# A change to a kernel

A Trainium2 kernel in raw Bass. Each change is traced through the code before it is run; then its result is given, and at the end why.

## The inputs

From the reference program:

~~~python
D_MODEL = 1024
BATCH = 1
SEQ = 512
DEPTH = 1
CHUNK = 64
N_LEFT_CHUNKS = 8
BAND = (N_LEFT_CHUNKS + 1) * CHUNK
ATT_HEADS = 8
ATT_HEAD_DIM = 64
D_ATT = ATT_HEADS * ATT_HEAD_DIM
D_CONV = D_MODEL // 2
CONV_WIDTH = 3
MAX_REL = 128
N_REL = 2 * MAX_REL + 1
EPS = 1e-6
NEG_BIG = -1e30
IN_SIZES = (D_ATT, D_ATT, D_ATT, D_ATT, D_CONV, D_CONV, D_CONV, D_CONV, D_MODEL, D_MODEL)
IN_COLS = sum(IN_SIZES)
IN_SPLITS = tuple(int(s) for s in np.cumsum(IN_SIZES)[:-1])
DEPTH_2 = 2
HEAD_DIM = 128
N_HEADS_A = 4
A_WIDTH = N_HEADS_A * HEAD_DIM
IDX_HEADS = 8
IDX_DIM = 64
IDX_TOPK_MAX = 256
N_HEADS_B = 4
GLA_DK = 64
GLA_DV = 128
GLA_GATE_RANK = 16
GLA_TAU = 16.0
B_WIDTH = N_HEADS_B * GLA_DV
N_HEADS_C = 8
C_WIDTH = N_HEADS_C * HEAD_DIM
SB_QBLOCK = 128
ROPE_THETA = 500000.0
ROPE_FRACTION = 4
D_FF = 4 * D_MODEL
N_EVEN = (DEPTH_2 + 1) // 2
N_ODD = DEPTH_2 // 2
AB_PROJ = sum(AB_SIZES)
_drawn_inputs = setup_inputs
def setup_inputs(seed=0):
    out = dict(first_inputs(seed))
    for name, value in second_inputs(seed + 1).items():
        if name != "x":
            out[name + "_2"] = value
    return out
def setup_inputs(seed=0):
    import zlib
    import numpy as np
    out = dict(_drawn_inputs(seed))
    spreads = {}
    factors = {'rel_bias': 4.642,
     'conv_b': 4.54,
     'gq_a_2': 8.0,
     'gk_a_2': 8.0,
     'b_gate_2': 2.978,
     'g_gla_2': 6.639,
     'gq_c_2': 8.0,
     'gk_c_2': 8.0}
    for name, (base, spread) in spreads.items():
        noise = np.random.default_rng([zlib.crc32(name.encode()), seed]).standard_normal(out[name].shape)
        drawn = base * np.exp(spread * noise) if base else spread * noise
        out[name] = __import__('jax').numpy.asarray(drawn.astype(out[name].dtype))
    for name, factor in factors.items():
        out[name] = (out[name] * factor).astype(out[name].dtype)
    return out
~~~

## The kernel

This version passes the check below. Parts that the changes do not touch are left out, as marked.

~~~python
from contextlib import ExitStack
import numpy as np
import concourse.bass as bass
from concourse import mybir
P = 128
S = 512
D = 1024
KC = D // P
NT = S // P
TW = 256
CH = 64
NCH = S // CH
# ... lines 13 to 17 left out
F = mybir.dt.float32
R = mybir.dt.float32r
# ... lines 20 to 63 left out
class Tally:
    def __init__(self, eng, sem):
        self.eng, self.sem, self.done, self.k, self.i, self.per = eng, sem, 0, 0, None, 0
# ... lines 67 to 70 left out
        self.done, self.i, self.k = self.done + n * self.per, None, 0
    def step(self, ins):
        ins.then_inc(self.sem, 1)
        if self.i is None:
            self.done += 1
            self.eng.wait_ge(self.sem, self.done)
        else:
            self.k += 1
            self.eng.wait_ge(self.sem, self.i * self.per + (self.done + self.k))
def build(nc, xT, wst, par_d, wg_d, rb_d, small_d, mask_d, tab_d, tok_d, gain_d, out):
    with ExitStack() as ctx:
        def sb(name, shape, dt=F):
            return ctx.enter_context(nc.sbuf_tensor(name, shape, dt))
        def sem(name):
            return ctx.enter_context(nc.semaphore(name))
        raw = [sb(f"raw{s}", [P, KC, TW]) for s in range(2)]
        wh = [sb(f"wh{s}", [P, KC, TW], R) for s in range(2)]
        wl = [sb(f"wl{s}", [P, KC, TW], R) for s in range(2)]
# ... lines 89 to 93 left out
        mh, ml, oh, ol = ch, cl, nh, nl
        wide = sb("wide", [P, 16, S])
        tmp = sb("tmp", [P, 8, S])
# ... lines 97 to 114 left out
        ps = {b: ctx.enter_context(nc.psum_tensor(f"ps_{b}", [P, S], F))
              for b in ("G0", "G1", "C0", "C1", "C2", "AV", "ST", "SX")}
# ... lines 117 to 128 left out
        eps4, gain_qk = tokn[:, 0:4], tokn[:, 4:6]
        TOK = [tuple(tokn[:, 8 + 20 * n + 4 * j:12 + 20 * n + 4 * j] for j in range(5)) for n in range(2)]
        turn_c, turn_s = SbB[:, 0:256], SbB[:, 256:512]
        tok_tab, tok_gain = SbB[:, 512:768], SbB[:, 768:832]
        bfar = cols[:, 16:24]
        loaded, par_in = sem("loaded"), sem("par_in")
# ... lines 135 to 141 stand in the diff
        consts_set, dve_set = sem("consts_set"), sem("dve_set")
        pool_step = sem("pool_step")
        dve_step, act_step = sem("dve_step"), sem("act_step")
        tanh_set, v_set = sem("tanh_set"), sem("v_set")
        s_max, s_exp, s_rec, p_ready = sem("s_max"), sem("s_exp"), sem("s_rec"), sem("p_ready")
        cat_lo, y_lo, hid_sq, hid_hi, hid_lo = (sem(n) for n in ("cat_lo", "y_lo", "hid_sq", "hid_hi", "hid_lo"))
        h_final = sem("h_final")
        tok_in, turn_set = sem("tok_in"), sem("turn_set")
        q_sq, q_ms, q_y0, q_y, q_norm, q_rot, q_turn = (sem(n) for n in (
            "q_sq", "q_ms", "q_y0", "q_y", "q_norm", "q_rot", "q_turn"))
        third_hi, third_lo = sem("third_hi"), sem("third_lo")
        sq_whole, sq_low = sem("sq_whole"), sem("sq_low")
        sq_ready, sq_added, sq_used, acc_set = (sem(n) for n in ("sq_ready", "sq_added", "sq_used", "acc_set"))
        masks_set = sem("masks_set")
        r_set, carried = sem("r_set"), sem("carried")
        st_x, st_y, st_applied = sem("st_x"), sem("st_y"), sem("st_applied")
        n_f, n_hi, n_lo = sem("n_f"), sem("n_hi"), sem("n_lo")
        tables_in = sem("tables_in")
        rope_x, rope_c, rope_out, x_set = sem("rope_x"), sem("rope_c"), sem("rope_out"), sem("x_set")
        idx_acc = sem("idx_acc")
        g_log, g_scan, g_exp, g_prod, g_silu = (sem(n) for n in ("g_log", "g_scan", "g_exp", "g_prod", "g_silu"))
        sp_log, a_ready = sem("sp_log"), sem("a_ready")
        ob_lo = sem("ob_lo")
        stored = sem("stored")
        def passed(eng, sem_, n):
            eng.wait_ge(sem_, n + 1)
# ... lines 168 to 175 left out
        def book_scores(hd):
            for b, bank in enumerate(MIX[side(hd)]):
                book(bank, ("score", hd, b))
        def book_turns(hd):
            for b, bank in enumerate(MIX[side(hd)]):
# ... lines 181 to 188 left out
        for half in range(2):
            book(f"C{half}", ("v", half))
# ... lines 191 to 203 left out
        for p in range(2):
            book("SX", ("gate", p))
            for n in (range(17) if p == 0 else ()):
                book(f"C{n % 3}", ("idx", n))
            book("C0", ("turnk", p))
            if p == 0:
                for n in range(17, 19):
                    book(f"C{n % 3}", ("idx", n))
# ... lines 212 to 217 left out
            if p == 0:
                for n in range(19, 24):
                    book(f"C{n % 3}", ("idx", n))
# ... lines 221 to 244 left out
        def settled(eng, key):
            b, n = use[key]
            passed(eng, moved[b], n + 1)
        def stands(eng, st, k):
            passed(eng, moved[f"G{st.bank(k)}"], st.block_use(k) + 1)
        def ready(eng, key):
            b, n = use[key]
            passed(eng, done[b], n + 1)
        def release(ins, key):
            ins.then_inc(moved[use[key][0]], 1)
        def bank_of(key):
            return ps[use[key][0]]
# ... lines 257 to 261 left out
                    + [("norm", 3), ("norm", 4)]
                    + [("qk", n) for n in range(8, 24)] + [("norm", 5)]):
            STAT[key], SQ[key] = nst, nsq
            nst += 1
            nsq += {("norm", 2): 2 * KC, ("norm", 1): 0}.get(key, KC if key[0] == "norm" else 1)
        LO_OF = {0: 0, 2: 2, 3: 3, 4: 4, 5: 5}
# ... lines 268 to 273 stand in the diff
            return wide[:, n:n + 2, :].rearrange("p a n -> p (a n)").rearrange("p (t n) -> p t n", t=NT)
        block = ctx.enter_context(nc.Block())
        @block.sync
        def _(sp):
            def load(slot, tile):
# ... lines 279 to 297 stand in the diff
            with nc.allow_non_contiguous_dma(reason="eight words to each partition"):
                sp.dma_start(bfar, far).then_inc(loaded, 16)
            HALF = TILE0["join1"] // 2
            def pair(i):
# ... lines 302 to 308 stand in the diff
            passed(sp, done["C2"], mix_use(4, "C2", 0))
            sp.dma_start(wg[32:48, :], wg_d).then_inc(tables_in, 16)
            GLA_END = (TILE0["dsa"] + 1) // 2 + 1
            with sp.Fori(HALF + 1, GLA_END) as i:
                pair(i)
            passed(sp, done["AV"], mix_use(4, "AV", 0))
            sp.dma_start(tok_tab, tok_d).then_inc(tok_in, 16)
            sp.dma_start(tok_gain, gain_d.to_broadcast([P, 64])).then_inc(tok_in, 16)
            ready(sp, ("gout", 1, 1))
            sp.dma_start(small[:, C_SN:C_SN + P], mask_d).then_inc(tables_in, 16)
            with sp.Fori(GLA_END, N_TILES // 2) as i:
                pair(i)
            for k in range(KC):
                stands(sp, Step("ffn1", 3), 8 + k)
                sp.dma_start(out[k * P:(k + 1) * P, :], h[:, k, :]).then_inc(stored, 16)
            sp.wait_ge(stored, 16 * KC)
        @block.tensor
        def _(pe):
            mm = nc.tensor.matmul
            booked = {}
            def take(key):
                b, n = use[key]
                assert booked.get(b, 0) == n, (key, booked.get(b, 0), n)
                booked[b] = n + 1
                passed(pe, moved[b], n)
            def take_block(st, k):
                passed(pe, moved[f"G{st.bank(k)}"], st.block_use(k))
                return ps[f"G{st.bank(k)}"]
            def give_block(ins, st, k):
                ins.then_inc(done[f"G{st.bank(k)}"], 1)
            def need_tile(st, k):
                pe.wait_ge(w_lo, st.tile(k) + 1)
            def three(o, ah, al, bh, bl, first, last):
                mm(o, ah, bh, start=first, stop=False)
                mm(o, ah, bl, start=False, stop=False)
                return mm(o, al, bh, start=False, stop=last)
            def project(st, k, tile, col, xh, xl, chunks=range(KC), xoff=0, each=None, end=False):
                o = take_block(st, k)
                s = st.slot(tile)
                chunks = list(chunks)
                for c in chunks:
                    if each is not None:
                        each(c)
                    last = three(o[:], wh[s][:, c, col:col + P], wl[s][:, c, col:col + P],
                                 xh[:, c - xoff, :], xl[:, c - xoff, :], c == chunks[0], c == chunks[-1])
                give_block(last, st, k)
            def project_some(st, k, xh, xl, chunks, first, last):
                o = take_block(st, k) if first else ps[f"G{st.bank(k)}"]
                s, col = st.slot(k // 2), k % 2 * P
                for c in chunks:
                    ins = three(o[:], wh[s][:, c, col:col + P], wl[s][:, c, col:col + P], xh[:, c, :], xl[:, c, :],
                                first and c == chunks[0], last and c == chunks[-1])
                if last:
                    give_block(ins, st, k)
            def project_v(st, k, tile, half, xh=mh, xl=ml, each=None):
                o = take_block(st, k)
                s = st.slot(tile)
                for a in range(2):
                    t = 2 * half + a
                    for c in range(KC):
                        if each is not None:
                            each(KC * a + c)
                        last = three(o[:, a * TW:(a + 1) * TW], xh[:, c, t * P:(t + 1) * P],
                                     xl[:, c, t * P:(t + 1) * P], wh[s][:, c, :],
                                     wl[s][:, c, :], c == 0, c == KC - 1)
                give_block(last, st, k)
            def norm_stat(n):
                pe.wait_ge(sq_added, ADD_OF[n] + (2 * KC if n == 2 else KC))
                if n == 2:
                    take(("sum2",))
                    mm(ps["AV"][:], ones[:], acc[1], start=True, stop=True).then_inc(done["AV"], 1)
                    pe.sem_inc(sq_used, 1)
                if n:
                    pe.wait_ge(st_applied, STAT[("norm", n)])
                mm(ps["ST"][:], ones[:], acc[0], start=True, stop=True).then_inc(sq_used, 1)
            def token_scales(n, r, at):
                take(("rt", n))
                pe.wait_ge(r_set, at)
                for t in range(NT):
                    last = mm(bank_of(("rt", n))[:, t:t + 1], r[:, t * P:(t + 1) * P], ones[:, 0:1] if n == 0 else ident[:, 0:1], start=True, stop=True)
                last.then_inc(done[use[("rt", n)][0]], 1)
            def head_stat(key):
                q = SQ[key]
                pe.wait_ge(st_applied, STAT[key])
                if key[0] == "qk":
                    n = key[1] - 8
                    pe.wait_ge(sq_low, n + 1)
                    mm(ps["ST"][:], ones_r[:], sq_parts[n % 2][0], start=True, stop=False)
                    mm(ps["ST"][:], ones_r[:], sq_parts[n % 2][1], start=False, stop=True).then_inc(sq_used, 1)
                    return
                pe.wait_ge(sq_ready, q + 1)
                mm(ps["ST"][:], ones[:], sq[:, q % 2, :], start=True, stop=True).then_inc(sq_used, 1)
            def last_gla_stat():
                q = SQ[("gla", 1, 1)]
                take(("stat",))
                pe.wait_ge(sq_ready, q + 1)
                mm(bank_of(("stat",))[:], ones[:], sq[:, q % 2, :], start=True, stop=True).then_inc(sq_used, 1)
                pe.sem_inc(done[use[("stat",)][0]], 1)
            def scores(hd, q, k, rows):
                before = hd >= 12
                for b in range(3):
                    take(("score", hd, b))
                for t in range(NT):
                    w, b = (t + 1) * P, MIX[side(hd)][CBANK[t]]
                    last = mm(ps[b][:, COFF[t]:COFF[t] + w], q[rows, t * P:(t + 1) * P],
                              k[rows, 0:w], start=True, stop=not before)
                    if before:
                        last = mm(ps[b][:, COFF[t] + t * P:COFF[t] + w], ident_r[:], mask_r[:],
# ... lines 417 to 419 left out
            def turns(hd, need):
                for b in range(3):
                    take(("turn", hd, b))
# ... lines 423 to 430 left out
                    if j != 2:
                        last.then_inc(done[b], 1)
            for b in ps:
                pe.sem_inc(done[b], 1)
            pe.wait_ge(consts_set, 1)
# ... lines 436 to 477 stand in the diff
                    ins = three(ps[b][:], wh[0][:, c, col], wl[0][:, c, col], nh[:, c, :], nl[:, c, :], c == 0, c == KC - 1)
                    if c == KC - 1:
                        ins.then_inc(done[b], 1)
            need_tile(st, 3)
            for k in range(2, 4):
                project(st, k, 3, k % 2 * P, nh, nl)
            with pe.Fori(0, 2) as i:
                st = Step("gates", i)
                for k in range(4):
                    if k % 2 == 0:
                        need_tile(st, k // 2)
# ... lines 489 to 491 left out
            with pe.Fori(0, 4) as i:
                st = Step("mix1", i)
                qs, ks = tmp[:, 0, :], tmp[:, 1, :]
                def block_(k):
                    if k % 2 == 0:
                        need_tile(st, k // 2)
                    project(st, k, k // 2, k % 2 * P, nh, nl)
                def sc():
                    stands(pe, st, 0)
                    stands(pe, st, 1)
                    for a in range(2):
                        for b in MIX[a]:
                            passed(pe, moved[b], mix_use(i, b, 0))
                    for t in range(NT):
                        w = (t + 1) * P
                        for a in range(2):
                            rows, b = slice(64 * a, 64 * a + 64), MIX[a][CBANK[t]]
                            ins = mm(ps[b][:, COFF[t]:COFF[t] + w], qs[rows, t * P:(t + 1) * P], ks[rows, 0:w],
# ... lines 510 to 512 left out
                def tr(a):
                    for b in MIX[a]:
                        passed(pe, moved[b], mix_use(i, b, 1))
# ... lines 516 to 524 left out
                def av():
                    passed(pe, moved["AV"], mix_use(i, "AV", 2))
                    pe.wait_ge(v_set, i * 2 + 2)
                    for j in range(NT):
                        for a in range(2):
                            b = MIX[a][TBANK[j]]
                            passed(pe, moved[b], mix_use(i, b, 2))
                            ins = mm(ps["AV"][64 * a:64 * a + 64, j * P:S], tmp[:, 2, j * P + 64 * a:j * P + 64 * a + 64],
# ... lines 533 to 547 left out
            with pe.Fori(0, 2) as i:
                st = Step("join1", i)
                for t in range(2):
                    need_tile(st, t)
                    for c in range(2):
                        k = 4 * t + 2 * c
                        project(st, k, t, c * P, ch, cl, range(4, 8))
                        passed(pe, moved["AV"], mix_use(4, "AV", 0))
                        project(st, k + 1, t, c * P, ch, cl, range(0, 4))
            def out_projection(name, xh, xl, need, chunks=range(KC)):
                with pe.Fori(0, 2) as i:
                    st = Step(name, i)
                    for t in range(2):
                        need_tile(st, t)
# ... lines 562 to 565 left out
            def fed_by(n):
                def each(c):
                    if c == KC - 1:
                        norm_stat(n)
                    pe.wait_ge(n_lo, 8 * LO_OF[n] + c + 1)
                return each
            def perm(r, x):
                take(("perm", r))
                stands(pe, Step("index", 0), r)
                mm(ps["SX"][:], small[:, C_P:C_P + P], x, start=True, stop=True).then_inc(done["SX"], 1)
            st = Step("index", 0)
            for k in range(6):
                if k % 2 == 0:
                    need_tile(st, k // 2)
                project(st, k, k // 2, (k % 2) * P, mh, ml, each=fed_by(2) if k == 0 else None)
                if k == 1:
                    token_scales(2, fb[:, 1, :], 2)
                if k:
                    perm(k - 1, tmp[:, 2 + (k - 1) % 2, :])
            def index_score(n):
                t, hh = IDX[n]
                rows = slice(64 * (hh % 2), 64 * (hh % 2) + 64)
                take(("idx", n))
# ... lines 589 to 595 left out
            for p in range(2):
# ... lines 597 to 663 left out
                for a in range(2):
# ... lines 665 to 670 left out
                    for t in range(NT):
                        last = mm(o[:, t * P:(t + 1) * P], vg[:, t, a * P:(a + 1) * P],
                                  PT[:, a * S + t * P:a * S + (t + 1) * P], start=t == 0, stop=False,
                                  skip_group_check=True)
                    for c in range(1, NCH):
                        last = mm(o[:, c * CH:(c + 1) * CH],
                                  states[rows, (c - 1) * 256 + a * P:(c - 1) * 256 + (a + 1) * P],
                                  qe[rows, c * CH:(c + 1) * CH], start=False, stop=c == NCH - 1,
                                  skip_group_check=True)
# ... lines 680 to 826 left out
            def rest_of_output(name):
                for k in range(2, 8):
                    st = Step(name, k // 4)
                    if k % 2 == 0:
                        need_tile(st, k % 4 // 2)
                    if name == "outc" and k == 2:
                        take_block(st, k)
# ... lines 834 to 842 left out
            def mlp(name, n, hid0):
                def part(i, first=False):
                    st = Step(name, i)
                    for k in range(8):
                        if k % 2 == 0:
                            need_tile(st, k // 2)
                        project(st, k, k // 2, k % 2 * P, mh, ml, each=fed_by(n) if first and k == 0 else None)
                    def hidden(c):
                        pe.wait_ge(hid_lo, i * 8 + (hid0 + c + 1))
                    for k in range(8, 16):
                        if k % 2 == 0:
                            need_tile(st, k // 2)
                        project(st, k, k // 2, k % 2 * P, oh, ol, each=hidden if k == 8 else None)
                part(0, first=True)
                with pe.Fori(1, 3) as i:
# ... lines 858 to 869 left out
        def _(act):
            A = nc.scalar.activation
            chain = Tally(act, act_step)
            def split(st, k, kb=None):
                kb = 2 * k if kb is None else kb
                s = st.slot(k + 1)
                act.wait_ge(raw_full[s], st.tile_use(k + 1) * 16 + 16)
                passed(act, done["G1"], st.block_use(kb))
                A(wh[s][:], raw[s][:], ACT.Copy).then_inc(w_hi, 1)
            def ready_block(st, k):
                passed(act, done[f"G{st.bank(k)}"], st.block_use(k) + 1)
                return ps[f"G{st.bank(k)}"]
            def copy_out(dst, st, k, scale=1.0, src=lambda o: o[:]):
                o = ready_block(st, k)
                A(dst, src(o), ACT.Copy, scale=scale).then_inc(moved[f"G{st.bank(k)}"], 1)
# ... lines 885 to 890 left out
            def rsqrt(key, root=ROOT):
# ... lines 892 to 894 left out
                chain.step(A(y, y, ACT.Exp, scale=-0.5))
# ... lines 896 to 900 left out
            def feed(n, c, odd):
                if not isinstance(c, int):
                    act.sem_inc(carried, 1)
                A(chunk(mh, c), chunk(h, c), ACT.Copy, scale=col_at(GAIN[n], c)).then_inc(n_hi, 1)
                for a in range(2 if n == 2 else 1):
# ... lines 906 to 909 left out
                    A(sq[:, (SQ[("norm", n)] + b) % 2, :], chunk(h, c), ACT.Square,
                      scale=col_at(GAIN[1], c) if a else 1.0).then_inc(sq_ready, 1)
# ... lines 912 to 917 left out
            def turned_out(hh):
                for b, (lo, w) in enumerate(((0, 512), (512, 384), (896, 384))):
                    ready(act, ("turn", hh, b))
                    release(A(MIX_PT[side(hh)][:, lo:lo + w], bank_of(("turn", hh, b))[:, 0:w], ACT.Copy), ("turn", hh, b))
            def functions(table):
# ... lines 923 to 952 stand in the diff
                for c in chunks:
                    act.wait_ge(n_f, c + 1)
                    A(nh[:, c, :], tmp[:, c % 2, :], ACT.Copy).then_inc(n_hi, 1)
            def token_values(j, half, o):
                for a in range(2):
                    t = 2 * half + a
                    ins = A(wide[:, j:j + 4:2, t * P:(t + 1) * P],
# ... lines 960 to 969 stand in the diff
                token_values(12, half, ps[f"C{half}"]).then_inc(moved[f"C{half}"], 1)
                normalised(6 + half)
            passed(act, done["C1"], 1)
            s2 = st.slot(3)
            act.wait_ge(raw_full[s2], st.tile_use(3) * 16 + 16)
            A(wh[s2][:], raw[s2][:], ACT.Copy).then_inc(w_hi, 1)
            for n, (b, key) in enumerate(Z):
                ready(act, key)
                A(tmp[:, 5 + n, :], ps[b][:], ACT.Tanh, scale=0.5).then_inc(tanh_set, 1)
            s2 = st.slot(4)
            act.wait_ge(raw_full[s2], st.tile_use(4) * 16 + 16)
            A(wh[s2][:], raw[s2][:], ACT.Copy).then_inc(w_hi, 1)
# ... lines 982 to 984 left out
            with act.Fori(0, 2) as i:
# ... lines 986 to 991 left out
            with act.Fori(0, 4) as i:
# ... lines 993 to 1001 left out
                def turned(a):
                    for b, (lo, w) in zip(MIX[a], ((0, 512), (512, 384), (896, 384))):
                        passed(act, done[b], mix_use(i, b, 2))
                        A(MIX_PT[a][:, lo:lo + w], ps[b][:, 0:w], ACT.Copy).then_inc(moved[b], 1)
# ... lines 1006 to 1019 left out
            with act.Fori(0, 2) as i:
# ... lines 1021 to 1023 left out
            def out_projection(name, n):
# ... lines 1025 to 1032 left out
                if name == "out1":
                    with act.Fori(0, 2) as i:
# ... lines 1035 to 1047 left out
            def values_out(dst, st, k, half):
                o = ready_block(st, k)
                for a in range(2):
                    t = 2 * half + a
                    last = A(dst[:, a * TW:(a + 1) * TW], o[:, a * TW:(a + 1) * TW], ACT.Copy, scale=rt[:, t:t + 1])
                last.then_inc(moved[f"G{st.bank(k)}"], 1)
            def index_relu(n):
# ... lines 1055 to 1059 left out
                A(sq[:, n % 2, 0:w], bank_of(("idx", n))[:, 0:w], ACT.Relu, scale=0.125).then_inc(
# ... lines 1061 to 1063 left out
            for p in range(2):
# ... lines 1065 to 1073 left out
                chain.step(A(tmp[:, 3, :], tmp[:, 3, :], ACT.Exp, scale=-1.0))
                A(tmp[:, 3, :], tmp[:, 3, :], ACT.Ln, bias=1.0).then_inc(g_log, 1)
                for k in range(6):
# ... lines 1077 to 1081 left out
                    if k == 1:
                        act.wait_ge(g_scan, 3 * p + 1)
                        A(eb, tmp[:, 3, :], ACT.Exp, scale=1 / 16).then_inc(g_exp, 1)
                        act.wait_ge(g_scan, 3 * p + 2)
                        A(qm, tmp[:, 2, :], ACT.Exp, scale=1 / 16).then_inc(g_exp, 1)
                        A(km, tmp[:, 2, :], ACT.Exp, scale=-1 / 16).then_inc(g_exp, 1)
                        act.wait_ge(g_scan, 3 * p + 3)
                        A(kd, kd, ACT.Exp, scale=1 / 16).then_inc(g_exp, 1)
# ... lines 1090 to 1094 left out
                    elif k == 4:
                        ready(act, ("turnk", p))
                        A(Sb[:, 0:S], ps["C0"][:], ACT.Copy).then_inc(moved["C0"], 1)
# ... lines 1098 to 1104 left out
                        A(tmp[:, 5, :], Sb[:, 512:1024], ACT.Tanh, scale=0.5).then_inc(g_silu, 1)
# ... lines 1106 to 1115 left out
                A(PTB[:, 0:S], tmp[:, 4, :], ACT.Tanh, scale=0.5).then_inc(g_silu, 1)
# ... lines 1117 to 1119 left out
            def attention_group(name, g, hd, prev, qk0, soft):
# ... lines 1121 to 1181 left out
                if hd is None:
# ... lines 1183 to 1194 left out
                    A(wh[s][:, KC // 2:, :], raw[s][:, KC // 2:, :], ACT.Copy).then_inc(w_hi, 1)
# ... lines 1196 to 1259 left out
                if not soft and g == 3:
                    act.wait_ge(raw_full[s], so_.tile_use(1) * 16 + 16)
                    passed(act, done["G1"], so_.block_use(0))
                    A(wh[s][:, :KC // 2, :], raw[s][:, :KC // 2, :], ACT.Copy).then_inc(third_hi, 1)
# ... lines 1264 to 1268 left out
            def mlp(name, hid0, key, n):
                def part(i, first=False, last=False):
                    st = Step(name, i)
                    for k in range(8):
                        if k % 2 == 0:
                            split(st, k // 2)
                        if first and k == 0:
# ... lines 1276 to 1284 left out
                part(0, first=True)
                with act.Fori(1, 3) as i:
# ... lines 1287 to 1297 left out
        def _(pool):
# ... lines 1299 to 1303 left out
                    pool.wait_ge(sq_ready, j + (SQ[("norm", n)] + 1))
                    pool.wait_ge(sq_added, j + (ADD_OF[n] - (1 if n == 2 else 0)))
                    g.tensor_tensor(acc[a], acc[a], sq[:, (SQ[("norm", n)] + b) % 2, :], ALU.add).then_inc(sq_added, 1)
            def clear(n):
                pool.wait_ge(sq_used, STAT[("norm", n)])
# ... lines 1309 to 1314 stand in the diff
                pool.wait_ge(s_rec, rec_at)
                pool.sem_inc(pool_step, 1)
                for t in range(NT):
                    x = MIX_Sb[a][:, OFF[t]:OFF[t] + (t + 1) * P]
                    g.tensor_scalar(x, x, MIX_REC[a][:, t:t + 1], 1.0, ALU.mult, ALU.mult).then_inc(p_ready, 1)
            stands(pool, Step("values", 0), 2)
            stands(pool, Step("values", 0), 3)
            with pool.Fori(0, 4) as i:
                passed(pool, moved["AV"], mix_use(i, "AV", 0))
# ... lines 1324 to 1333 left out
            def out_squares(name, n):
                clear(n)
                with pool.Fori(0, 2) as i:
# ... lines 1337 to 1343 left out
            def split(st, k):
                s = st.slot(k + 1)
                pool.wait_ge(w_hi, st.tile(k + 1) + 1)
                pool.wait_ge(w_lo, st.tile(k + 1))
                for c in range(KC):
                    ins = g.tensor_tensor(wl[s][:, c, :], raw[s][:, c, :], wh[s][:, c, :].bitcast(F), ALU.subtract)
                ins.then_inc(w_lo, 1)
# ... lines 1351 to 1366 left out
            def turn_tables():
# ... lines 1368 to 1373 left out
                for a in range(2):
                    own, other = slice(16 * a, 16 * a + 16), slice(16 - 16 * a, 32 - 16 * a)
# ... lines 1376 to 1389 left out
            def mlp(name, hid0, n):
# ... lines 1391 to 1400 left out
                with pool.Fori(0, 3) as i:
# ... lines 1402 to 1404 left out
            for n in range(16):
# ... lines 1406 to 1413 left out
                g.tensor_tensor(lo, whole, hi.bitcast(F), ALU.subtract).then_inc(sq_low, 1)
            so_ = Step("outc", 0)
            s = so_.slot(1)
            for a, ready_ in enumerate((third_hi, w_hi)):
                pool.wait_ge(ready_, so_.tile(1) + 1 if a else 1)
                if a:
                    pool.wait_ge(w_lo, so_.tile(1))
                for c in range(a * KC // 2, (a + 1) * KC // 2):
                    ins = g.tensor_tensor(wl[s][:, c, :], raw[s][:, c, :], wh[s][:, c, :].bitcast(F), ALU.subtract)
                ins.then_inc(w_lo if a else third_lo, 1)
# ... lines 1424 to 1426 left out
        def _(dve):
# ... lines 1428 to 1430 left out
            def split(st, k, kb=None):
                s = st.slot(k + 1)
                dve.wait_ge(w_hi, st.tile(k + 1) + 1)
                v.tensor_tensor(wl[s][:], raw[s][:], wh[s][:].bitcast(F), ALU.subtract).then_inc(w_lo, 1)
            def split_part(st, k, a):
                s, x = st.slot(k + 1), slice(a * KC // 2, (a + 1) * KC // 2)
                dve.wait_ge(w_hi, st.tile(k + 1) + 1)
                ins = tt(wl[s][:, x, :], raw[s][:, x, :], wh[s][:, x, :].bitcast(F), ALU.subtract)
                if a:
                    ins.then_inc(w_lo, 1)
            def ready_block(st, k):
                passed(dve, done[f"G{st.bank(k)}"], st.block_use(k) + 1)
# ... lines 1443 to 1449 left out
            def parts(hi, lo, x, sem_):
                step(v.tensor_copy(hi, x))
                v.tensor_tensor(lo, x, hi.bitcast(F), ALU.subtract).then_inc(sem_, 1)
            stt, ts, tt = v.scalar_tensor_tensor, v.tensor_scalar, v.tensor_tensor
# ... lines 1454 to 1458 left out
            def mean_square(key, n, eps=None):
                dve.wait_ge(sq_used, STAT[key] + 1)
                if eps is None:
                    last = key == ("gla", 1, 1)
                    return ts(LAST_ROOT[2] if last else tmp[:, 7, :], (bank_of(("stat",)) if last else ps["ST"])[:],
# ... lines 1464 to 1476 left out
            def low(n, c):
                dve.wait_ge(n_hi, c + (8 * LO_OF[n] + 1))
                stt(out=chunk(ml, c), in0=chunk(h, c), scalar=col_at(GAIN[n], c), in1=chunk(mh, c).bitcast(F),
                    op0=ALU.mult, op1=ALU.subtract).then_inc(n_lo, 1)
# ... lines 1481 to 1486 left out
                v.reciprocal(MIX_REC[a], MIX_SUM[a]).then_inc(s_rec, 1)
            for b in ps:
                dve.sem_inc(moved[b], 1)
            step(v.memset(eps_c, EPS))
            step(v.memset(extra[:], 0.0))
# ... lines 1492 to 1505 stand in the diff
                    dve.wait_ge(sq_added, c)
                tt(acc[0], acc[0] if c > 1 else wide[:, 0, :], wide[:, c, :], ALU.add).then_inc(sq_added, 1)
# ... lines 1508 to 1527 stand in the diff
            moved_use(ts(rt, bank_of(("rt", 0))[:, 0:4], 1.0 / P, None, ALU.mult), ("rt", 0))
            def scaled(c):
                stt(out=tmp[:, c % 2, :], in0=h[:, c, :], scalar=par[:, G_NORM + c:G_NORM + c + 1], in1=tmp[:, 5, :],
                    op0=ALU.mult, op1=ALU.mult).then_inc(n_f, 1)
            scaled(0)
            scaled(1)
            for c in range(KC):
                dve.wait_ge(n_hi, KC + c + 1)
                tt(nl[:, c, :], tmp[:, c % 2, :], nh[:, c, :].bitcast(F), ALU.subtract).then_inc(n_lo, 1)
                if c < KC - 2:
# ... lines 1538 to 1543 stand in the diff
                moved_use(stt(out=wide[:, 2 * n + 9, :], in0=tmp[:, 5 + n, :], scalar=1.0,
                              in1=ps[b][:], op0=ALU.add, op1=ALU.mult), key)
            split(st, 3)
            for k in range(2, 4):
                dve.wait_ge(tanh_set, k + 1)
                moved_block(stt(out=wide[:, 2 * k + 9, :], in0=tmp[:, 5 + k % 2, :], scalar=1.0,
# ... lines 1550 to 1552 left out
            with dve.Fori(0, 2) as i:
# ... lines 1554 to 1556 left out
            with dve.Fori(0, 4) as i:
# ... lines 1558 to 1565 left out
                def biased(a):
# ... lines 1567 to 1571 left out
                    passed(dve, done[b0], mix_use(i, b0, 1))
# ... lines 1573 to 1576 left out
                    passed(dve, done[b1], mix_use(i, b1, 1))
# ... lines 1578 to 1580 left out
                    passed(dve, done[b2], mix_use(i, b2, 1))
# ... lines 1582 to 1584 left out
                    for b in MIX[a]:
                        passed(dve, moved[b], mix_use(i, b, 1))
# ... lines 1587 to 1593 left out
                moved_block(tt(up[:, 2:2 + S], o, tmp[:, 4, :], ALU.mult), st, 3)
# ... lines 1595 to 1599 left out
                moved_block(tt(conv, ready_block(st, 4), conv, ALU.mult), st, 4)
# ... lines 1601 to 1607 left out
                tt(dyn(cl, 4), fb[:, 1, :], dyn(ch, 4).bitcast(F), ALU.subtract).then_inc(cat_lo, 1)
                split(st, 3)
                passed(dve, done["AV"], mix_use(i, "AV", 3))
# ... lines 1611 to 1613 left out
                step(tt(dyn(cl, 0), fb[:, 0, :], dyn(ch, 0).bitcast(F), ALU.subtract))
                dve.sem_inc(moved["AV"], 1)
            chain.end(4)
            with dve.Fori(0, 2) as i:
                st = Step("join1", i)
                chain.loop(i, 8)
                for t in range(2):
                    for c in range(2):
# ... lines 1622 to 1634 left out
                        step(tt(fb[:, 0, :], fb[:, 0, :], fb[:, 1, :], ALU.add))
                        step(ts(at(nh, 0), fb[:, 0, :], 0.5, None, ALU.mult))
                        stt(out=at(nl, 0), in0=fb[:, 0, :], scalar=0.5, in1=at(nh, 0).bitcast(F), op0=ALU.mult,
                            op1=ALU.subtract).then_inc(y_lo, 1)
                        dve.wait_ge(y_lo, i * 4 + (n + 1))
            chain.end(2)
            def residual(name, n):
                def part(i, whole=True):
                    st = Step(name, i)
                    for t in range(2):
                        if name == "outc" and t and not whole:
                            dve.wait_ge(w_lo, st.tile(2))
                        if t or whole:
                            split(st, t)
                        for c in range(2):
                            k = 2 * t + c
                            hk = chunk(h, i * 4 + k)
                            if name == "outc" and k == 2 and not whole:
                                ready(dve, ("third",))
                                moved_use(tt(hk, hk, bank_of(("third",))[:], ALU.add), ("third",))
# ... lines 1655 to 1766 left out
            for p in range(2):
# ... lines 1768 to 1773 left out
                tt(tmp[:, 2, :].rearrange("p (c t) -> p c t", t=CH), cum,
                   cum[:, :, 31:32].to_broadcast([P, NCH, CH]), ALU.subtract).then_inc(g_scan, 1)
                if p:
                    settled(dve, ("turnk", 0))
                tt(wide[:, 12, :].rearrange("p (c t) -> p c t", t=CH), cum[:, :, 63:64].to_broadcast([P, NCH, CH]),
                   cum, ALU.subtract).then_inc(g_scan, 1)
# ... lines 1780 to 1837 left out
            def attention_group(name, g, hd, prev, qk0, soft):
# ... lines 1839 to 1860 left out
                def rotated(k):
# ... lines 1862 to 1872 left out
                    tt(x[:, :, 0:32], a.rearrange("p (r j) -> p r j", r=4), bb, ALU.add).then_inc(q_rot, 1)
# ... lines 1874 to 1911 left out
                if hd is None:
                    weights(prev, False)
                    weights(prev + 1, last=prev)
                    if soft:
                        dve.wait_ge(w_lo, TILE0["outab"] + 1)
# ... lines 1917 to 1979 left out
            def mlp(name, hid0, key, n):
                def part(i, first=False, last=False):
                    st = Step(name, i)
                    for k in range(8):
# ... lines 1984 to 1991 left out
                        tt(ol[:, k, :], tmp[:, 2 + k % 2, :], oh[:, k, :].bitcast(F), ALU.subtract).then_inc(hid_lo, 1)
# ... lines 1993 to 2066 left out
def rotary(head):
    rot = head // 4
    half = rot // 2
# ... lines 2070 to 2110 left out
~~~

## The check

Each version is built for the chip and then run in the instruction-level simulator with its race detector on. The run must end, and the outputs must be finite and agree with the reference within bounds. A version can fail by a data race, a semaphore race, a deadlock, NaN or inf, wrong values, a read of memory that it has not written, or a refusal by the build. The simulator fills memory that was never written with NaN and refuses most reads of bytes that still belong to an earlier tile. The race detector takes semaphore waits and drains, with what follows from them, as order. Queue order serves between TensorE's matmuls and transposes, except in the row-tile case below; on another engine it does not order a compute instruction's write after an earlier compute instruction's read, whatever the distance. It also counts as data races, when nothing orders them, two engines on one PSUM bank and 32-partition quadrant, reads included; two matmuls from different row tiles of one tiling mode into one bank and quadrant; and two Pool instructions in which different Q7 cores both read or both write the same 16 partitions, the cores being counted from each operand's start partition. A wait on an engine's compute instruction covers its earlier compute instructions. Most reads of SBUF or PSUM bytes last written under another tensor's name are refused, padding included.

## Change 1, to the kernel above

~~~diff
--- before.py
+++ after.py
@@ -135,7 +135,9 @@
         h_in = [sem(f"h_in{k}") for k in range(KC)]
         raw_full = [sem(f"raw_full{s}") for s in range(2)]
         raw_half = [sem(f"raw_half{s}") for s in range(2)]
-        half_hi, half_lo = sem("half_hi"), sem("half_lo")
+        second_in = [sem(f"second_in{c}") for c in range(KC)]
+        part_hi, part_lo, part_used = sem("part_hi"), sem("part_lo"), sem("part_used")
+        third_tile_hi, third_tile_lo = sem("third_tile_hi"), sem("third_tile_lo")
         w_hi, w_lo = sem("w_hi"), sem("w_lo")
         done = {b: sem(f"done_{b}") for b in ps}
         moved = {b: sem(f"moved_{b}") for b in ps}
@@ -268,6 +270,9 @@
         ADD_OF = {0: 0, 2: 8, 3: 24, 4: 32, 5: 40}
         GAIN = [par[:, b:b + KC] for b in (G_NORM, G_FINAL)] + [gain2] + [par[:, b:b + KC] for b in (G_FFN0, G_MIX1, G_FFN1)]
         tabI = (tabs[:, 2, :], tabs[:, 3, :])
+        LAG = 2
+        PARTS = [(s, k - LAG * s) for k in range(KC + LAG) for s in range(2) if 0 <= k - LAG * s < KC]
+        PART_AT = {x: n + 1 for n, x in enumerate(x for x in PARTS if x[1] < KC - 1)}
         HALVES = (((0, 0, 384), (1, 384, 384)), ((2, 768, 512),))
         def values_of(g):
             n = 3 if g % 2 else 12
@@ -279,19 +284,22 @@
                 sp.dma_start(raw[slot][:].rearrange("p k n -> p (k n)"),
                              wst[tile].rearrange("a p n -> (a p) n") if not isinstance(tile, int)
                              else wst[tile]).then_inc(raw_full[slot], 16)
-            def load_half(s, a):
-                sem_ = raw_full[s] if a else raw_half[s]
+            def load_half(a):
                 w = KC * TW // 2
-                sp.dma_start(raw[s][:, a * KC // 2:(a + 1) * KC // 2, :].rearrange("p k n -> p (k n)"),
-                             wst[s][:, a * w:(a + 1) * w]).then_inc(sem_, 16)
-            load_half(0, 0)
+                sp.dma_start(raw[0][:, a * KC // 2:(a + 1) * KC // 2, :].rearrange("p k n -> p (k n)"),
+                             wst[2][:, a * w:(a + 1) * w]).then_inc(raw_full[0] if a else raw_half[0], 16)
             sp.dma_start(par[:], par_d).then_inc(par_in, 16)
-            for k in range(KC):
-                if k == 2:
-                    load_half(0, 1)
-                sp.dma_start(h[:, k, :], xT[k * P:(k + 1) * P, :]).then_inc(h_in[k], 16)
-            load_half(1, 0)
-            load_half(1, 1)
+            for s, c in PARTS:
+                sem_ = raw_full[s] if c == KC - 1 else (second_in if s else h_in)[c]
+                sp.dma_start(raw[s][:, c, :], wst[s][:, c * TW:(c + 1) * TW]).then_inc(sem_, 16)
+                if not s:
+                    sp.dma_start(h[:, c, :], xT[c * P:(c + 1) * P, :]).then_inc(h_in[c], 16)
+            sp.wait_ge(part_lo, PART_AT[0, KC // 2 - 1])
+            load_half(0)
+            sp.wait_ge(w_lo, 1)
+            load_half(1)
+            sp.wait_ge(w_lo, 2)
+            load(1, 3)
             sp.dma_start(small[:], small_d).then_inc(loaded, 16)
             sp.dma_start(bias, rb_d.rearrange("h p n -> p h n")).then_inc(loaded, 16)
             far = rb_d[:, P - 1:P, 0:1].rearrange("h a b -> (a b) h").to_broadcast([P, 8])
@@ -302,7 +310,7 @@
                 for s in range(2):
                     sp.wait_ge(w_lo, i * 2 + (s - 1))
                     load(s, bass.ds(i * 2 + s, 1))
-            with sp.Fori(1, HALF + 1) as i:
+            with sp.Fori(2, HALF + 1) as i:
                 pair(i)
             sp.wait_ge(s_max, 32)
             sp.dma_start(tabs[:, 2:4, :], tab_d.rearrange("a p n -> p a n")).then_inc(tables_in, 16)
@@ -436,42 +444,38 @@
             for _ in range(14):
                 mm(ps["ST"][:, 0:P], ones[:], ones[:], start=True, stop=True)
             st = Step("values", 0)
-            o = [take_block(st, k) for k in range(2)]
-            for c in range(KC):
-                if c == 0:
-                    pe.wait_ge(half_lo, 1)
-                if c == KC // 2:
-                    need_tile(st, 0)
+            for half in range(2):
+                take(("v", half))
+            o = [[take_block(st, k) for k in range(2)], [bank_of(("v", half)) for half in range(2)]]
+            for s, c in PARTS:
+                if s == 0 and c == KC - 1:
+                    norm_stat(0)
+                if c == KC - 1:
+                    need_tile(st, s)
+                else:
+                    pe.wait_ge(part_lo, PART_AT[s, c])
                 pe.wait_ge(n_lo, c + 1)
                 for t in range(NT):
                     x, w = slice(t * P, (t + 1) * P), slice(t % 2 * TW, (t % 2 + 1) * TW)
-                    first = c == 0 and t % 2 == 0
-                    mm(o[t // 2][:, w], mh[:, c, x], wh[0][:, c, :], start=first, stop=False, skip_group_check=True)
-                    mm(o[t // 2][:, w], mh[:, c, x], wl[0][:, c, :], start=False, stop=False, skip_group_check=True)
-                    ins = mm(o[t // 2][:, w], ml[:, c, x], wh[0][:, c, :], start=False, stop=c == KC - 1,
-                             skip_group_check=True)
+                    first, b = c == 0 and t % 2 == 0, o[s][t // 2]
+                    mm(b[:, w], mh[:, c, x], wh[s][:, c, :], start=first, stop=False, skip_group_check=True)
+                    mm(b[:, w], mh[:, c, x], wl[s][:, c, :], start=False, stop=False, skip_group_check=True)
+                    ins = mm(b[:, w], ml[:, c, x], wh[s][:, c, :], start=False, stop=c == KC - 1, skip_group_check=True)
                     if c == KC - 1 and t % 2:
-                        give_block(ins, st, t // 2)
-            for half in range(2):
-                take(("v", half))
-                o = bank_of(("v", half))
-                for a in range(2):
-                    t = 2 * half + a
-                    for c in range(KC):
-                        if half == a == 0 and c == 0:
-                            pe.wait_ge(half_lo, 2)
-                        if half == a == 0 and c == KC // 2:
-                            norm_stat(0)
-                            need_tile(st, 1)
-                        if half == 1 and a == 0 and c == 2:
-                            token_scales(0, tmp[:, 5, :], 1)
-                        ins = three(o[:, a * TW:(a + 1) * TW], mh[:, c, t * P:(t + 1) * P], ml[:, c, t * P:(t + 1) * P],
-                                    wh[1][:, c, :], wl[1][:, c, :], c == 0, c == KC - 1)
-                ins.then_inc(done[f"C{half}"], 1)
-            need_tile(st, 2)
+                        if s:
+                            ins.then_inc(done[f"C{t // 2}"], 1)
+                        else:
+                            give_block(ins, st, t // 2)
+                if s == 0 and c == KC // 2 - 1:
+                    ins.then_inc(part_used, 1)
+            token_scales(0, tmp[:, 5, :], 1)
             for b, key in Z:
                 take(key)
             for c in range(KC):
+                if c == 0:
+                    pe.wait_ge(third_tile_lo, 1)
+                if c == KC // 2:
+                    need_tile(st, 2)
                 pe.wait_ge(n_lo, KC + c + 1)
                 for k, (b, key) in enumerate(Z):
                     col = slice(k * P, (k + 1) * P)
@@ -923,30 +927,37 @@
                 nc.scalar.preload_act_table_set(table)
             LOG, TANH = "natural_log_exp_and_others", "exp_and_others"
             functions(LOG)
-            def first_half(s):
-                act.wait_ge(raw_half[s], 16)
-                A(wh[s][:, 0:KC // 2, :], raw[s][:, 0:KC // 2, :], ACT.Copy).then_inc(half_hi, 1)
-            def second_half(s):
-                act.wait_ge(raw_full[s], 16)
-                A(wh[s][:, KC // 2:KC, :], raw[s][:, KC // 2:KC, :], ACT.Copy).then_inc(w_hi, 1)
             def first_square(c):
                 A(wide[:, c, :], h[:, c, :], ACT.Square).then_inc(sq_ready, 1)
-            first_half(0)
-            act.wait_ge(par_in, 16)
-            for c in range(KC):
-                if c == 3:
-                    second_half(0)
-                act.wait_ge(h_in[c], 16)
-                A(mh[:, c, :], h[:, c, :], ACT.Copy, scale=GAIN[0][:, c:c + 1]).then_inc(n_hi, 1)
-                if c:
-                    first_square(c - 1)
-            first_square(KC - 1)
-            first_half(1)
-            second_half(1)
+            def half_tile(a):
+                x = slice(a * KC // 2, (a + 1) * KC // 2)
+                return A(wh[0][:, x, :], raw[0][:, x, :], ACT.Copy)
+            for s, c in PARTS:
+                last = c == KC - 1
+                if s:
+                    act.wait_ge(raw_full[1] if last else second_in[c], 16)
+                else:
+                    act.wait_ge(h_in[c], 16 if last else 32)
+                    if last:
+                        act.wait_ge(raw_full[0], 16)
+                A(wh[s][:, c, :], raw[s][:, c, :], ACT.Copy).then_inc(w_hi if last else part_hi, 1)
+                if s == 0:
+                    if c == 0:
+                        act.wait_ge(par_in, 16)
+                    A(mh[:, c, :], h[:, c, :], ACT.Copy, scale=GAIN[0][:, c:c + 1]).then_inc(n_hi, 1)
+                    if c:
+                        first_square(c - 1)
+                    if last:
+                        first_square(c)
             st = Step("values", 0)
-            split(st, 1, 2)
+            act.wait_ge(raw_half[0], 16)
+            act.wait_ge(part_used, 1)
+            half_tile(0).then_inc(third_tile_hi, 1)
             rsqrt(("norm", 0))
             functions(TANH)
+            act.wait_ge(raw_full[0], 32)
+            passed(act, done["G1"], 1)
+            half_tile(1).then_inc(w_hi, 1)
             def tanh_half(dst, st, k):
                 return A(dst, ready_block(st, k)[:], ACT.Tanh, scale=0.5)
             def normalised(*chunks):
@@ -960,10 +971,11 @@
                             o[:, a * TW:(a + 1) * TW].rearrange("p (j n) -> p j n", j=2), ACT.Copy,
                             scale=rt[:, t:t + 1])
                 return ins
+            normalised(0, 1)
             settled(act, ("rt", 0))
             for k in range(2):
                 token_values(8, k, ready_block(st, k)).then_inc(moved[f"G{k}"], 1)
-                normalised(*((0, 1), (2, 3))[k])
+                normalised(2 + k)
             normalised(4, 5)
             for half in range(2):
                 ready(act, ("v", half))
@@ -1309,6 +1321,12 @@
                 for a in range(2 if n == 2 else 1):
                     g.memset(acc[a], 0.0).then_inc(acc_set, 1)
                 pool.wait_ge(acc_set, {2: 2, 3: 3, 4: 4, 5: 5}[n])
+            pool.wait_ge(w_hi, 3)
+            pool.wait_ge(w_lo, 2)
+            pool.wait_ge(third_tile_lo, 1)
+            for c in range(KC // 2, KC):
+                ins = g.tensor_tensor(wl[0][:, c, :], raw[0][:, c, :], wh[0][:, c, :].bitcast(F), ALU.subtract)
+            ins.then_inc(w_lo, 1)
             pool.wait_ge(loaded, 16 * 3)
             g.memset(bias[0:64, :, 192:256], NEG).then_inc(consts_set, 1)
             def normalise(rec_at, a):
@@ -1492,14 +1510,6 @@
             dve.wait_ge(par_in, 16)
             tt(gain2[:], par[:, G_FINAL:G_FINAL + KC], par[:, G_MIX0:G_MIX0 + KC], ALU.mult).then_inc(dve_set, 1)
             dve.wait_ge(dve_set, 1)
-            def first_half(s):
-                x = slice(0, KC // 2)
-                dve.wait_ge(half_hi, s + 1)
-                tt(wl[s][:, x, :], raw[s][:, x, :], wh[s][:, x, :].bitcast(F), ALU.subtract).then_inc(half_lo, 1)
-            def second_half(s):
-                x = slice(KC // 2, KC)
-                dve.wait_ge(w_hi, s + 1)
-                tt(wl[s][:, x, :], raw[s][:, x, :], wh[s][:, x, :].bitcast(F), ALU.subtract).then_inc(w_lo, 1)
             def first_sum(c):
                 dve.wait_ge(sq_ready, c + 1)
                 if c > 1:
@@ -1508,20 +1518,25 @@
                 if c == 1:
                     dve.wait_ge(sq_added, 1)
                     dve.sem_inc(sq_added, 1)
-            first_half(0)
-            for c in range(KC):
-                if c == 3:
-                    second_half(0)
-                low(0, c)
-                if c > 3:
-                    first_sum(c - 3)
-            first_half(1)
-            for c in range(KC - 3, KC):
-                first_sum(c)
+            for s, c in PARTS:
+                last = c == KC - 1
+                if last:
+                    dve.wait_ge(w_hi, s + 1)
+                else:
+                    dve.wait_ge(part_hi, PART_AT[s, c])
+                tt(wl[s][:, c, :], raw[s][:, c, :], wh[s][:, c, :].bitcast(F), ALU.subtract).then_inc(
+                    w_lo if last else part_lo, 1)
+                if s == 0:
+                    low(0, c)
+                    if c > 1:
+                        first_sum(c - 1)
+                    if last:
+                        first_sum(c)
             st = Step("values", 0)
-            second_half(1)
             mean_square(("norm", 0), D).then_inc(st_x, 1)
-            split(st, 1)
+            dve.wait_ge(third_tile_hi, 1)
+            x = slice(0, KC // 2)
+            tt(wl[0][:, x, :], raw[0][:, x, :], wh[0][:, x, :].bitcast(F), ALU.subtract).then_inc(third_tile_lo, 1)
             newton(("norm", 0), tmp[:, 5, :]).then_inc(r_set, 1)
             dve.wait_ge(r_set, 1)
             ready(dve, ("rt", 0))
@@ -1538,6 +1553,7 @@
                     dve.wait_ge(n_lo, KC + c + 1)
                     scaled(c + 2)
             applied()
+            dve.wait_ge(w_lo, 3)
             split(st, 2)
             for n, (b, key) in enumerate(Z):
                 dve.wait_ge(tanh_set, n + 1)
~~~

### Trace

1. Hunks in order.
- Semaphores: `half_hi`/`half_lo` go; `second_in[0..7]`, `part_hi`, `part_lo`, `part_used`, `third_tile_hi`, `third_tile_lo` come.
- Constants: `LAG`, `PARTS`, `PART_AT`.
- SP loads: tiles 0 and 1 arrive chunk by chunk, tile 2 in halves, tile 3 whole. Touches `raw`, `h`, `h_in`, `raw_half[0]`, `raw_full`.
- SP loop: `pair` starts at 2.
- PE: both value tiles are interleaved over G0, G1, C0, C1. `norm_stat(0)` and `token_scales` move, and the Z loop waits in halves.
- ACT start: per-chunk `wh`, `mh`, squares; tile 2 in halves.
- ACT: order of `normalised`.
- Pool: second half of tile 2's `wl[0]`, third `w_lo`.
- DVE helpers removed, chunk loop added, first half of tile 2's `wl[0]`.
- DVE: `wait_ge(w_lo, 3)` before `split(st, 2)`.

2. `PARTS` by hand: k=0 gives (0,0); k=1 (0,1); k=2 (0,2),(1,0); k=3 (0,3),(1,1); k=4 (0,4),(1,2); k=5 (0,5),(1,3); k=6 (0,6),(1,4); k=7 (0,7),(1,5); then (1,6),(1,7). `PART_AT` skips c=7: (0,0)=1, (0,1)=2, (0,2)=3, (1,0)=4, (0,3)=5, (1,1)=6, (0,4)=7, (1,2)=8, (0,5)=9, (1,3)=10, (0,6)=11, (1,4)=12, (1,5)=13, (1,6)=14. ACT and DVE walk the same list and increment `part_hi`/`part_lo` only when c<7, so counts match positions.

3. Does the shared `h_in[c]` let a wait pass early? For c<7 the weight DMA and the x DMA each add 16, and ACT waits 32, the full sum; the Trainium skill on DMA semaphores warns about partial counts, and 32 cannot be partial here. For c=7 the weight goes to `raw_full[0]`, and ACT waits `h_in[7]` 16 and `raw_full[0]` 16. Tile 1 uses `second_in[c]` 16, and `raw_full[1]` 16 for c=7.

4. Can the second use of `raw_full` meet the first wait? `load_half(1)` is issued after `sp.wait_ge(w_lo, 1)`, which follows DVE (0,7), `w_hi` 1, and so ACT's wait for 16. `load(1, 3)` follows `w_lo` 2 likewise. Totals become 32 each, which is what `tile_use*16+16` asks for a slot's second tile.

5. Overwrite of `raw[0]`: chunks 0..3 are refilled after `part_lo` ≥ 5, that is DVE's (0,3). DVE had waited `part_hi` 5, so ACT's reads are done too. Chunks 4..7 are refilled after `w_lo` 1, DVE's (0,7). `raw[1]` is refilled after `w_lo` 2. Tile 4 comes through `pair(2)`, with `w_lo` ≥ 3; that third increment is Pool's, after `third_tile_lo` 1, so both halves' readers are finished. Closed.

6. DVE loop. First trip: wait `part_hi` 1, `wl[0][:,0]`, `low(0,0)`. At (0,2): `first_sum(1)` puts `sq_added` at 1, then `sem_inc` gives 2. At (0,3): `first_sum(2)` waits 2, makes 3. At (0,7): `first_sum(6)` makes 7, `first_sum(7)` makes 8. It needs `sq_ready` 8; ACT issues square c-1 at each c and squares 6 and 7 at (0,7). Neither loop waits for PE. No cycle there.

7. PE loop. `take(("v", half))` runs before all matmuls, needing `moved` ≥ 1 on C0/C1, supplied by DVE's initial increments. PE's takes stay in the order v, then rt, then Z, so the booking assertion sees the same sequence.
Accumulation: does interleaving spoil a bank? `first` is true at c=0 for t=0 and t=2, once per bank; t=1 and t=3 at c=0 use start=False on bits just cleared and overwrite. Tile 0 uses G0/G1 and tile 1 uses C0/C1, so a start flag clears only its own bank, as the Trainium skill's PSUM page puts the zero region at one bank. At c=7, t=1 and t=3 signal G0/G1 or C0/C1 after all chunks.

8. Operands for PE: at (0,3) the wait is `part_lo` 5, which covers `wl[0][:,3]` and, through `part_hi`, `wh[0][:,3]`. At c=7 it is `w_lo` s+1. `n_lo` ≥ c+1 covers `ml` and, through DVE's `n_hi` wait, `mh`. `norm_stat(0)` at (0,7) waits `sq_added` 8 from step 6, which needs nothing from PE.

9. Tile 2 overwrites `wh[0]`/`wl[0]` while tile 0 is live: is each read closed? `part_used` rises on the t=3 last matmul of (0,3); matmuls complete in order, so chunks 0..3 of tile 0 are read. ACT waits it before `half_tile(0)`; DVE's old reads are covered because PE waited `part_lo` 5. DVE writes `wl[0]` 0..3 after `third_tile_hi`, which follows `part_used` and `raw_half[0]`. For 4..7, ACT waits `raw_full[0]` 32 and `done["G1"]` ≥ 2: initial 1 plus the give at (0,7), t=3. Pool writes after `w_hi` 3. All four halves are closed.

10. Mixed incrementers of `w_lo`: DVE gives 1 and 2, Pool waits 2 and gives 3, DVE waits 3 before `split(st, 2)` gives 4. No two are unordered. `w_hi` is ACT's alone: 1, 2, 3, 4. Pool's four subtractions start at partition 0 and touch different columns, in SBUF only; the last one's increment covers the others.

11. Deadlock tour. ACT: `raw_half[0]` needs SP at `part_lo` 5; `part_used` needs PE (0,3); then `rsqrt` needs DVE `mean_square`, which needs PE `norm_stat`. DVE then waits `third_tile_hi`, issued before `rsqrt`, then `newton`. PE's `token_scales` waits `r_set` 1 after (1,7), and DVE's `ready(("rt", 0))` follows. ACT's `half_tile(1)` needs SP's `w_lo` 1 and G1 only. ACT `normalised(0, 1)` waits `n_f` 1 and 2, from DVE after rt is scaled, which needs no later ACT work. `normalised(2 + k)` gives 2, 3, then 4, 5, 6, 7: `n_hi` order is kept, and G0/G1 blocks are already complete. PE in Z waits `third_tile_lo` 1, then `w_lo` 3 at c=4, from Pool, which waits only for ACT and DVE work already passed.

12. Suspicion: `pe.wait_ge(consts_set, 1)` at PE's start. Pool's bias memset, now behind tile 2, also increments `consts_set`; if it were the first increment, PE would wait on Pool and Pool, through `w_hi` 3, on PE. The line that fills `ones` and signals it is left out. The memset's own data is `bias`, not `ones`, so a separate writer of `ones` must exist; whether it signals is not printed. This remains a small risk, not a finding.

13. SP issues `small`, bias and far after `w_lo` 2; the printed `loaded` user is Pool's 48, still three DMAs, and tiles 0 and 1 need nothing from them. Rows of tile 3: `wh[1]` is rewritten after `done["C1"]` ≥ 2, the (1,7) t=3 matmul. `tmp[:,5,:]` is overwritten by tanh after Z is done, which follows `token_scales` in PE order and `n_lo` 16, after the last `scaled` read. Closed.

14. Weighing: no race, count mismatch or cycle follows from printed lines. The riskiest new access is `half_tile(0)` over `wh[0]` while tile 0 is still in use, closed by `act.wait_ge(part_used, 1)`. The open point is step 12's unseen first increment. The forecast is that the version passes.

Verdict before the run: it passes the check (chance of passing: 85 in 100).

### Result

The version passed the check. It also gave the right result on a Trainium2 chip.

## Why change 1 passed

A near version failed with a data race:

~~~text
RaceCondition: Single-core race (core 0)
WRITE(raw0) without proper synchronization with prior op READ(raw0) which is DVE instruction #36, but this WRITE is only synchronized with DVE instructions through #35. The current op is SDMA packets on HWDGE queue of SP (qSPDynamicHW) engines 0,1,2,3,4,5,6,7,8,9,10,11,12,13,14,15 (#31 on engine 0).
Prior Instruction I-9694 : DVE TensorTensor wait:S[third_tile_hi]>=1 out=[dt.float32r@wl0_set:[[2048, 128], [1, 1024]]] in=[dt.float32@raw0_set:[[2048, 128], [1, 1024]], dt.float32@wh0_set:[[2048, 128], [1, 1024]]] op=AluOpType.subtract  update:S[third_tile_lo]++1
[cut]
~~~

From that version to this one:

~~~diff
--- before.py
+++ after.py
@@ -1324,4 +1324,5 @@
             pool.wait_ge(w_hi, 3)
             pool.wait_ge(w_lo, 2)
+            pool.wait_ge(third_tile_lo, 1)
             for c in range(KC // 2, KC):
                 ins = g.tensor_tensor(wl[0][:, c, :], raw[0][:, c, :], wh[0][:, c, :].bitcast(F), ALU.subtract)
~~~

The easiest place to break is the refill of `raw[0]` after tile 2. In `pair(2)`, SP waits `i * 2 + (s - 1)`, which is 3 on `w_lo` for s=0, then loads `raw[0]`.

That third increment is Pool's, from subtracting chunks 4 to 7. Chunks 0 to 3 are subtracted by DVE, which signals only `third_tile_lo`. `pool.wait_ge(third_tile_lo, 1)` puts DVE's read before Pool's increment, so one `w_lo` count stands for both halves.

The near version lacks only that line. Pool's remaining waits, `w_hi` 3 and `w_lo` 2, follow ACT's work and DVE's earlier tile-1 subtraction, not the DVE half. The message names that read: waiting on `S[third_tile_hi]>=1`, 1024 elements per partition, updating `third_tile_lo`. The SP write to `raw0` was ordered only through DVE #35, and the read is #36. The write is likely the `pair(2)` load; the message does not name its source line.

The deciding rule comes from the check and the message: a DMA write must be ordered after every earlier compute reader of its bytes by semaphore waits or drains, or what follows from them.

Tile 2's overwrite of `wh[0]` holds by `part_used` for the first half and by `passed(act, done["G1"], 1)` for the second.

The trace in hindsight. The forecast was right. Step 5 decided it: it took `pair(2)` at `w_lo` ≥ 3 and closed it because "that third increment is Pool's, after `third_tile_lo` 1". That is exactly the order whose absence raced in the near version. Step 14 named `part_used` as the riskiest guard, while the near run shows the Pool wait guarding another real hazard. The recounted `PART_AT` values 1 to 14, `sq_added` 8, `raw_full` 32 and `done["G1"]` 2 agree with the code. Step 12 rested on a left-out first increment of `consts_set`, and step 7's order of takes rested partly on left-out booking lines; the pass settles both for the simulator's check.

To carry over. When a buffer's consumption is split between two engines but its refill waits on one engine's counter, check that the counting engine first waits for the other engine's reads.
